# A change to a kernel

A Trainium2 kernel in Tile. Each change is traced through the code before it is run; then its result is given, and at the end why.

## The inputs

From the reference program:

~~~python
D_MODEL = 1024
BATCH = 1
SEQ = 512
DEPTH = 1
CTX_LEN = 256
GRID_W = 64
D_CONV = D_MODEL
CONV_WIDTH = 3
GLA_HEADS = 4
GLA_DK = D_MODEL // (2 * GLA_HEADS)
GLA_DV = D_MODEL // GLA_HEADS
GLA_RANK = 16
GLA_TAU = 16.0
GLA_CHUNK = 64
QK_DIM = GLA_HEADS * GLA_DK
V_DIM = GLA_HEADS * GLA_DV
D_FF = 4 * D_MODEL
N_MOD = 6
RMS_EPS = 1e-6
IN_SPLITS = (D_CONV, D_CONV, D_CONV, QK_DIM, QK_DIM, V_DIM, V_DIM, GLA_RANK, GLA_RANK, D_MODEL, D_MODEL)
N_IN = sum(IN_SPLITS)
kernel_name = "hybrid_shortconv_gla_prefix_dit_block"
_drawn_inputs = setup_inputs
def setup_inputs(seed: int = 0) -> dict:
    key = jax.random.key(seed)
    ks = jax.random.split(key, 24)
    nrm = jax.random.normal
    f32 = jnp.float32
    d = D_MODEL
    return {
        "x": nrm(ks[0], (BATCH, SEQ, d), f32),
        "c": nrm(ks[1], (BATCH, d), f32),
        "ctx": nrm(ks[2], (BATCH, CTX_LEN, d), f32),
        "c_ctx": nrm(ks[3], (d,), f32),
        "w_ada": nrm(ks[4], (DEPTH, d, N_MOD * d), f32) * (0.5 * d ** -0.5),
        "b_ada": nrm(ks[5], (DEPTH, N_MOD * d), f32) * 0.01,
        "g_norm1": 1.0 + 0.01 * nrm(ks[6], (DEPTH, d), f32),
        "w_in": nrm(ks[7], (DEPTH, d, N_IN), f32) * d ** -0.5,
        "b_in": nrm(ks[8], (DEPTH, N_IN), f32) * 0.01,
        "conv_w": nrm(ks[9], (DEPTH, CONV_WIDTH, D_CONV), f32) * CONV_WIDTH ** -0.5,
        "w_conv_out": nrm(ks[10], (DEPTH, D_CONV, d), f32) * D_CONV ** -0.5,
        "w_a2_f": nrm(ks[11], (DEPTH, GLA_RANK, QK_DIM), f32) * GLA_RANK ** -0.5,
        "b_a_f": 1.0 + 0.1 * nrm(ks[12], (DEPTH, QK_DIM), f32),
        "w_a2_b": nrm(ks[13], (DEPTH, GLA_RANK, QK_DIM), f32) * GLA_RANK ** -0.5,
        "b_a_b": 1.0 + 0.1 * nrm(ks[14], (DEPTH, QK_DIM), f32),
        "g_gla_norm": 1.0 + 0.01 * nrm(ks[15], (DEPTH, V_DIM), f32),
        "w_gla_out": nrm(ks[16], (DEPTH, V_DIM, d), f32) * V_DIM ** -0.5,
        "w_o": nrm(ks[17], (DEPTH, d, d), f32) * d ** -0.5,
        "g_norm2": 1.0 + 0.01 * nrm(ks[18], (DEPTH, d), f32),
        "w_up": nrm(ks[19], (DEPTH, d, D_FF), f32) * d ** -0.5,
        "w_down": nrm(ks[20], (DEPTH, D_FF, d), f32) * D_FF ** -0.5,
        "g_final": 1.0 + 0.01 * nrm(ks[21], (d,), f32),
    }
def setup_inputs(seed=0):
    import zlib
    import numpy as np
    out = dict(_drawn_inputs(seed))
    spreads = {}
    factors = {'ctx': 17.419,
     'c_ctx': 25.816,
     'b_ada': 3.232,
     'g_norm1': 21.391,
     'b_in': 23.159,
     'w_a2_f': 5.052,
     'b_a_f': 200.0,
     'w_a2_b': 3.294,
     'b_a_b': 179.631,
     'g_gla_norm': 200.0,
     'g_norm2': 200.0,
     'g_final': 158.323}
    for name, (base, spread) in spreads.items():
        noise = np.random.default_rng([zlib.crc32(name.encode()), seed]).standard_normal(out[name].shape)
        drawn = base * np.exp(spread * noise) if base else spread * noise
        out[name] = __import__('jax').numpy.asarray(drawn.astype(out[name].dtype))
    for name, factor in factors.items():
        out[name] = (out[name] * factor).astype(out[name].dtype)
    return out
~~~

## The kernel

This version passes the check below. Parts that the changes do not touch are left out, as marked.

~~~python
from contextlib import ExitStack
import concourse.bass as bass
import concourse.tile as tile
from concourse import mybir
from concourse._compat import with_exitstack
from concourse.masks import make_identity
F32 = mybir.dt.float32
F32R = mybir.dt.float32r
BF16 = mybir.dt.bfloat16
I32 = mybir.dt.int32
AF = mybir.ActivationFunctionType
ALU = mybir.AluOpType
P = 128
HP = P // 2
D = 1024
SEQ = 512
CTX = 256
KT = D // P
MT = SEQ // P
MC = CTX // P
HEADS = 4
DK = 128
DV = 256
RANK = 16
TAU = 16.0
EPS = 1e-6
GRID_W = 64
D_FF = 4 * D
NFF = D_FF // P
LEVELS = 7
C_XA, C_B, C_C, C_Q, C_K, C_V, C_R = 0, 1024, 2048, 3072, 3584, 4096, 5120
# ... lines 32 to 39 stand in the diff
    es: ExitStack,
    tc: tile.TileContext,
    x, c, ctx, c_ctx, w_ada, b_ada, g_norm1, w_in, b_in, conv_w, w_conv_out,
    w_a2_f, b_a_f, w_a2_b, b_a_b, g_gla_norm, w_gla_out, w_o, g_norm2,
    w_up, w_down, g_final, out,
):
    nc = tc.nc
    x, ctx, w_ada, w_in = x[0], ctx[0], w_ada[0], w_in[0]
    conv_w, w_conv_out, w_gla_out, w_o = conv_w[0], w_conv_out[0], w_gla_out[0], w_o[0]
# ... lines 49 to 57 stand in the diff
            self.engine = engine
        def __getattr__(self, name):
            op = getattr(self.engine, name)
            def traced(*args, **kwargs):
                ins = op(*args, **kwargs)
                if Engine.ordered:
                    tc.keep_in_program_order(ins)
                return ins
            return traced
# ... lines 67 to 74 stand in the diff
    def raw_tile(name):
        return wp.tile([P, 1024], F32, tag="raw", name=name, bufs=NRAW)
    def pinned(ins):
        tc.keep_in_program_order(ins)
    def split(src, hi, lo):
        act.copy(out=hi, in_=src)
        dve.tensor_tensor(out=lo, in0=src, in1=hi.bitcast(F32), op=ALU.subtract)
    def parts_of(name, src):
        got = blk(name + "h", F32R), blk(name + "l", F32R)
        split(src, *got)
        return got
    def weights(name, src):
        raw = raw_tile("r_" + name)
        a, b = src.shape[1], src.shape[2]
        nc.sync.dma_start(out=raw.rearrange("p (a b) -> p a b", a=a), in_=src)
        hi = wp.tile([P, 1024], F32R, tag="hi", name="h_" + name)
# ... lines 91 to 96 stand in the diff
            pe.matmul(ps, l, r, start=False, stop=stop and r is (rl if late else rh))
    def cols(w, c0, n=P):
        return w[:, c0:c0 + n].rearrange("(k p) c -> p k c", p=P)
    def rows(w, k0, c0):
        return w[k0 * P:(k0 + 2) * P, c0:c0 + 512].rearrange("(k p) c -> p k c", p=P)
    def rstd(name, ss, n):
        w = ss.shape[1]
        v = sp.tile([P, w], F32, tag="rs_v", name="v_" + name)
        y = sp.tile([P, w], F32, tag="rs_y", name="y_" + name)
        t = sp.tile([P, w], F32, tag="rs_t", name="t_" + name)
        dve.tensor_scalar(out=v, in0=ss, scalar1=1.0 / n, scalar2=EPS, op0=ALU.mult, op1=ALU.add)
# ... lines 108 to 111 left out
        dve.tensor_scalar(out=t, in0=t, scalar1=-0.5, scalar2=1.5, op0=ALU.mult, op1=ALU.add)
        dve.tensor_tensor(out=y, in0=y, in1=t, op=ALU.mult)
        return y
    def rstd_col(name, first, last, n):
        b, v, y, t = (sp.tile([P, 1], F32, tag="rc_" + i, name=f"{i}_{name}") for i in "bvyt")
        dve.tensor_scalar(out=b, in0=first, scalar1=1.0 / n, scalar2=EPS, op0=ALU.mult, op1=ALU.add)
        act.activation(out=t, in_=last, func=AF.Ln, scale=1.0 / n, bias=b)
        act.activation(out=y, in_=t, func=AF.Exp, scale=-0.5)
        dve.scalar_tensor_tensor(out=v, in0=last, scalar=1.0 / n, in1=b, op0=ALU.mult, op1=ALU.add)
        dve.scalar_tensor_tensor(out=t, in0=y, scalar=y, in1=v, op0=ALU.mult, op1=ALU.mult)
        dve.tensor_scalar(out=t, in0=t, scalar1=-0.5, scalar2=1.5, op0=ALU.mult, op1=ALU.add)
        return y, t
# ... lines 124 to 131 stand in the diff
    def ada_raw(k, q):
        raw = raw_tile(f"wa_{k}_{q}")
        for g in range(2):
            c0 = g * D + k * P
            nc.sync.dma_start(out=raw.rearrange("p (k g m) -> p k g m", k=KT // 2, g=2)[:, :, g, :],
                              in_=w_ada[q * 512:(q + 1) * 512, c0:c0 + P].rearrange("(k p) c -> p k c", p=P))
        return raw
# ... lines 139 to 150 stand in the diff
        return wr
# ... lines 152 to 165 stand in the diff
    vec(nc.gpsimd, vec_a, 16, b_ada)
    vec(nc.gpsimd, vec_a, 64, g_norm1[0])
    vec(nc.gpsimd, vec_a, 72, g_norm2[0])
    vec(nc.gpsimd, vec_a, 80, g_gla_norm[0])
    vec(nc.gpsimd, vec_b, 0, b_in[0:C_LRF])
    vec(nc.gpsimd, vec_b, 48, b_in[C_GA:])
    nc.gpsimd.dma_start(out=vec_b[64:88, :], in_=conv_w.rearrange("t (r q) -> (t r) q", q=P))
    vec(nc.gpsimd, vec_b, 88, b_a_f[0])
    vec(nc.gpsimd, vec_b, 92, b_a_b[0])
    for s, (c0, w) in enumerate(((C_LRF, w_a2_f), (C_LRB, w_a2_b))):
        for i in range(3):
            r0 = 64 * s + 16 * i
            nc.gpsimd.dma_start(out=vec_b[96:97, r0:r0 + 16], in_=b_in[c0:c0 + RANK].unsqueeze(0))
            nc.gpsimd.dma_start(out=a2[r0:r0 + 16, :], in_=w[0])
    nc.sync.dma_start(out=lr_raw, in_=cols(w_in, C_LRF, 2 * RANK))
    col_a = const.tile([P, 88], F32, name="col_a")
    col_b = const.tile([P, 97], F32, name="col_b")
    def ca(i):
        return col_a[:, i:i + 1]
# ... lines 185 to 191 stand in the diff
            dve.scalar_tensor_tensor(out=junk, in0=src, scalar=1.0, in1=src, op0=ALU.mult, op1=ALU.mult, accum_out=dst)
    def scaled(eng, dst, src, scale):
        if eng is act:
            return act.activation(out=dst, in_=src, func=AF.Copy, scale=scale)
        else:
            return dve.tensor_scalar(out=dst, in0=src, scalar1=scale, scalar2=None, op0=ALU.mult)
    def token_sums(toks, ss, m):
        for hf in range(2):
            sum_sq(ss[:, m, hf:hf + 1], toks[m][hf], (act, dve)[hf])
    def token_rstd(name, ss):
        tot = sp.tile([P, ss.shape[1]], F32, tag="rs_s", name="s_" + name)
        dve.tensor_tensor(out=tot, in0=ss[:, :, 0], in1=ss[:, :, 1], op=ALU.add)
        return rstd(name, tot, D)
    def normalized(toks, r, hf, c0=0, c1=512):
# ... lines 206 to 212 left out
    def low_rank_products(ps, h, k0):
        for k in range(k0, k0 + 4):
            g = slice(32 * (k - k0), 32 * (k - k0) + 32)
            pe.matmul(ps[g], lr_raw[:, k, :], h[k], start=k0 == 0, stop=k0 > 0)
    def low_rank_parts(ps, n):
        parts = blk("lrp")[:, 0:n]
        act.copy(out=parts, in_=ps)
        return parts
    def low_rank_sum(parts, n):
        ps = psum("ps_lrs")[:, 0:n]
        pe.matmul(ps, lr_sel, parts, start=True, stop=True)
        return ps
    def constants():
        ps = psum("ps_vb")
        pe.transpose(out=ps[:, 0:97], in_=vec_b, identity=ident[:97, :97])
        dve.tensor_copy(out=col_b, in_=ps[:, 0:97])
        a2h, a2l = blk("a2h", F32R), blk("a2l")
        act.copy(out=a2h, in_=a2)
# ... lines 231 to 238 stand in the diff
    m_01 = const.tile([P, 1], F32, name="m_01")
    m_1, m_2 = row_m[:, 1:2], row_m[:, 2:3]
    a2s = blk("a2s", F32R)
    mod = const.tile([P, KT, 2, 2], F32, name="mod")
    c_hi, c_lo, c_f32, h_f32, wk = [], [], [], [], []
    _, h_hi = big("hh")
    _, h_lo = big("hl")
    def key_weights(k):
        wr = key_raws.pop(k)
        wk.append((blk(f"wkh_{k}", F32R), blk(f"wkl_{k}", F32R)))
        split(wr, *wk[k])
    def mod_products(k):
        psm = psum("ps_mod")
        for kk in range(KT):
            g = slice(32 * (kk % 4), 32 * (kk % 4) + 32)
            w = mod_w[k][kk // 4].rearrange("p (k n) -> p k n", k=KT // 2)
            pe.matmul(psm[g, 0:256], silu_w[:, kk, :], w[:, kk % 4, :], start=kk < 4, stop=kk >= 4)
# ... lines 256 to 262 stand in the diff
        psm = psum("ps_mc")
        for g in range(2):
            pe.matmul(psm[:, 2 * g:2 * g + 2], sm[:, g * P:(g + 1) * P], sel[:, 0:2], start=True, stop=True)
        dve.tensor_scalar(out=mod[:, k, 0, :], in0=psm[:, 0:2], scalar1=ca(16 + k), scalar2=None, op0=ALU.add)
        dve.tensor_scalar(out=mod[:, k, 1, :], in0=psm[:, 2:4], scalar1=ca(24 + k), scalar2=ca(64 + k), op0=ALU.add, op1=ALU.mult)
    def transposed(name, toks, k):
        pst = psum(name)
# ... lines 270 to 272 left out
    def latent_h(k, pst=None):
        pst = pst or transposed("ps_xt", x_tok, k)
        h_f32.append(blk("h_f32"))
        modulated(pst, h_hi[k], h_lo[k], h_f32[k], mod[:, k, 1, 0:1], mod[:, k, 0, 0:1])
    Engine.ordered = True
    dve.tensor_scalar(out=par, in0=par, scalar1=HP - 1, scalar2=None, op0=ALU.bitwise_and)
    dve.tensor_tensor(out=lev, in0=lev, in1=par, op=ALU.bitwise_xor)
    for l in range(LEVELS - 1):
        dve.tensor_scalar(out=masks[:, l, :], in0=lev, scalar1=1 << l, scalar2=None, op0=ALU.is_ge)
    for l in range(LEVELS - 2):
        dve.tensor_tensor(out=masks[:, l, :], in0=masks[:, l, :], in1=masks[:, l + 1, :], op=ALU.subtract)
    dve.tensor_tensor(out=ident2, in0=ident[:, 0:HP], in1=ident[:, HP:P], op=ALU.add)
    dve.tensor_scalar(out=ident2, in0=ident2, scalar1=2.0, scalar2=None, op0=ALU.mult)
    act.copy(out=ones_r, in_=ones)
    tmp_g = const.tile([P, 2, 4], F32, name="tmp_g")
    dve.tensor_reduce(out=tmp_g, in_=ident.rearrange("p (s g r) -> p s g r", s=2, g=4), axis=mybir.AxisListType.X, op=ALU.add)
    dve.tensor_tensor(out=row_m, in0=tmp_g[:, 0, 0:3], in1=tmp_g[:, 1, 0:3], op=ALU.add)
    dve.tensor_tensor(out=m_02, in0=row_m[:, 0:1], in1=row_m[:, 2:3], op=ALU.add)
# ... lines 291 to 297 stand in the diff
                        in_=sel[:, 16 * s:16 * s + 16].unsqueeze(1).to_broadcast([P, 3, RANK]))
    ps = psum("ps_c")
    pe.transpose(out=ps[:, 0:16], in_=vec_a[0:16, :], identity=ident[:16, :16])
    silu_c = const.tile([P, KT, 2], F32, name="silu_c")
    act.activation(out=silu_c, in_=ps[:, 0:16].rearrange("p (s k) -> p k s", s=2), func=AF.Silu)
    dve.tensor_copy(out=silu_w[:, :, 0:2], in_=silu_c)
    mod_w = {0: wa_first}
    pinned(nc.scalar.preload_act_table_set(TABLES))
    ss_x = const.tile([P, MT, 2], F32, name="ss_x")
    for m in range(MT):
        token_sums(x_tok, ss_x, m)
        if m == 2:
            ps = psum("ps_va")
            pe.transpose(out=ps[:, 0:88], in_=vec_a, identity=ident[:88, :88])
# ... lines 312 to 316 left out
    sm = mod_rows(0, psm)
# ... lines 318 to 333 left out
    for k in range(KT):
# ... lines 335 to 351 left out
        for h in range(HEADS):
            if h == 0 and k + 1 < KT:
                sm = mod_rows(k + 1)
            if h == 2 and k + 1 < KT:
                with tc.high_priority(offset=60):
                    mod_cols(k + 1, sm)
                    latent_h(k + 1)
            mm3(ps_k[h], wk[k][0][:, h * P:(h + 1) * P], wk[k][1][:, h * P:(h + 1) * P], h_hi[k], h_lo[k], st, sp_, st)
        mm3(ps_q0, wq[0][:, k, :], wq[1][:, k, :], h_hi[k], h_lo[k], st, sp_)
    class Stream:
        def __init__(self, plan, ahead):
            self.plan, self.ahead = plan, ahead
            self.done, self.used, self.live, self.ready = 0, 0, 0, {}
# ... lines 365 to 371 stand in the diff
            self.used += 1
            self.pump()
            got, w = self.ready.pop(self.used - 1)
            assert got == name, (got, name)
            return w
        def free(self):
            self.live -= 1
            self.pump()
    plan = [("v", rows(w_in, 2 * g, C_V + 512 * hf)) for hf in range(2) for g in range(KT // 2)]
    plan.append(("q", cols(w_in, C_Q + DK)))
    for j in range(KT):
        plan += [("xa", cols(w_in, C_XA + j * P)), ("c", cols(w_in, C_C + j * P)), ("b", cols(w_in, C_B + j * P))]
        if j in (1, 4):
            plan.append(("q", cols(w_in, C_Q + (2 if j == 1 else 3) * DK)))
# ... lines 386 to 393 stand in the diff
        act.activation(out=hi, in_=ps, func=AF.Identity, bias=cb(96))
        dve.tensor_scalar(out=full, in0=ps, scalar1=cb(96), scalar2=None, op0=ALU.add)
        dve.tensor_tensor(out=full, in0=full, in1=hi.bitcast(F32), op=ALU.subtract)
        dve.tensor_scalar(out=full, in0=full, scalar1=m_1, scalar2=None, op0=ALU.mult)
        dve.scalar_tensor_tensor(out=st, in0=hi.bitcast(F32), scalar=m_02, in1=full, op0=ALU.mult, op1=ALU.add)
        return st
    def log_decay(name, st, h, s, dst):
        n = dst.shape[1]
        ps = psum("ps_g" + name)[:, 0:n]
# ... lines 403 to 411 left out
    v_lat = [[None, None] for _ in range(MT)]
    v_ctx = [[None, None] for _ in range(MC)]
    lr_lat = low_rank("l", low_rank_sum(lr_parts, SEQ), SEQ)
    q_t[0] = blk("q_0")
    dve.tensor_scalar(out=q_t[0], in0=ps_q0, scalar1=cb(24), scalar2=float(DK) ** -0.5, op0=ALU.add, op1=ALU.mult)
    for h in range(HEADS):
        k_lat.append(blk(f"k_{h}"))
        act.activation(out=k_lat[h], in_=ps_k[h], func=AF.Identity, bias=cb(28 + h))
    ss_c = const.tile([P, MC, 2], F32, name="ss_c")
    for m in range(MC):
        token_sums(c_tok, ss_c, m)
    r_c = token_rstd("c", ss_c)
    for hf in range(2):
        normalized(c_tok, r_c, hf)
# ... lines 426 to 433 stand in the diff
        s0[h] = blk(f"s0_{h}")
        ls = [blk("cls")[:, 0:CTX] for _ in range(2)]
        w = [blk("cw")[:, 0:CTX] for _ in range(2)]
        for s in range(2):
            log_decay("c", lr_ctx[0], h, s, ls[s])
        dve.memset(w[0][:, CTX - 1:CTX], 0.0)
        dve.memset(w[1][:, 0:1], 0.0)
        yield
        dve.tensor_tensor_scan(out=w[0][:, 0:CTX - 1][:, ::-1], data0=ls[0][:, 1:CTX][:, ::-1],
                                     data1=zero[:, 0:CTX - 1], initial=0.0, op0=ALU.add, op1=ALU.add)
        dve.tensor_tensor_scan(out=w[1][:, 1:CTX], data0=ls[1][:, 0:CTX - 1],
                                     data1=zero[:, 0:CTX - 1], initial=0.0, op0=ALU.add, op1=ALU.add)
# ... lines 446 to 449 left out
        ps = psum("ps_kwt")
# ... lines 451 to 457 left out
        ps = psum("ps_s0")
# ... lines 459 to 462 left out
        act.copy(out=s0[h], in_=ps)
    def scores(name, k, q, off):
        ps = psum(name)[:, 0:MT * HP].rearrange("p (c t) -> p c t", c=MT)
# ... lines 466 to 470 left out
    def values_of(name, vt, h):
        got = []
        for m in range(len(vt)):
            if m % 2 == 0:
                hi, lo = blk(name + "h", F32R), blk(name + "l", F32R)
            ms = slice((m % 2) * DV, (m % 2 + 1) * DV)
# ... lines 477 to 481 left out
    def attention(h):
# ... lines 483 to 497 left out
        ps = scores("ps_sd", kk, q, 0)
# ... lines 499 to 554 left out
        for _ in cst:
# ... lines 556 to 563 left out
        for i in range(MT - 1):
            prev, sb = sb, blk("st")
            ps = psum("ps_st")
            for s in range(2):
                m = orders[s][i]
                cs = slice(s * DV, (s + 1) * DV)
# ... lines 570 to 580 left out
        for m in (1, 2, 0, 3):
            ps = psum("ps_o")[:, 0:DV]
            ms = slice(m * P, (m + 1) * P)
            mm3(ps, *(t[:, ms] for t in sc_p), *vl[m], True, False)
            mm3(ps, *(t[:, ms] for t in lpf_p), *st_p[0][m], False, False)
            mm3(ps, *(t[:, ms] for t in lrb_p), *st_p[1][m], False, True)
            dve.tensor_copy(out=v_of(o_tok, m, h), in_=ps)
            sum_sq(ss[:, m:m + 1], ps, act)
# ... lines 589 to 591 left out
        r = rstd("o", ss, DV)
        for m in range(MT):
            scaled(act, v_of(o_tok, m, h), v_of(o_tok, m, h), r[:, m:m + 1])
        heads_done.append(h)
# ... lines 596 to 602 stand in the diff
            nc.gpsimd.memset(acc[hf], 0.0)
            nc.gpsimd.dma_start(out=acc[hf][0:1, :], in_=b_ada[c0:c0 + 512].unsqueeze(0))
        for k in range(KT):
            wa = raw_tile("wa")
            nc.sync.dma_start(out=wa, in_=w_ada[k * P:(k + 1) * P, i * D:(i + 1) * D])
            for hf in range(2):
                dve.scalar_tensor_tensor(out=acc[hf], in0=wa[:, hf * 512:(hf + 1) * 512], scalar=silu_c[:, k, 0:1],
                                               in1=acc[hf], op0=ALU.mult, op1=ALU.add)
            yield
# ... lines 612 to 618 stand in the diff
        for hf in range(2):
            ps = psum("ps_ar")
            pe.matmul(ps, ones_r, parts[hf][0], start=True, stop=False)
            pe.matmul(ps, ones_r, parts[hf][1], start=False, stop=True)
            act.copy(out=acc[hf], in_=ps)
# ... lines 624 to 627 left out
    sh2 = const.tile([P, KT], F32, name="sh2")
    def second_mods():
        yield from ada_sum(3)
        ps = psum("ps_ac")
        for k in range(KT):
            pe.matmul(ps[:, k:k + 1], ada[3][k // 4][:, (k % 4) * P:(k % 4 + 1) * P], ones[:, 0:1], start=True, stop=True)
# ... lines 634 to 636 left out
        for hf in range(2):
            g2 = blk("g2")
            nc.gpsimd.dma_start(out=g2, in_=g_norm2[0][hf * 512:(hf + 1) * 512].partition_broadcast(P))
            dve.scalar_tensor_tensor(out=ada[4][hf], in0=ada[4][hf], scalar=1.0, in1=g2, op0=ALU.add, op1=ALU.mult)
        yield from ada_rows(2)
    def tiles(name, act, wt):
        ps = psum("ps_" + name)
        for k in range(KT):
            mm3(ps, wt[0][:, k, :], wt[1][:, k, :], act[k][0], act[k][1], k == 0, k == KT - 1)
        return ps
    h_lat = list(zip(h_hi, h_lo))
    def project(name, act=None):
        wt = ws.take(name)
        ps = tiles(name, act or h_lat, wt)
        ws.free()
        return ps
    def context_h():
# ... lines 654 to 660 stand in the diff
            c_f32.append(bf[:, o:o + CTX])
            modulated(pst[:, 0:CTX], c_hi[k], c_lo[k], c_f32[k], mod[:, k, 1, 1:2], mod[:, k, 0, 1:2])
    ya, gate, gb, og = [], [], [], []
    def projections():
        for hf in range(2):
            vb = blk(f"vb_{hf}")
            nc.gpsimd.dma_start(out=vb, in_=b_in[C_V + 512 * hf:C_V + 512 * hf + 512].partition_broadcast(P))
            wv = [ws.take("v") for _ in range(KT // 2)]
            for m in range(MT + MC):
                if hf == 0 and m == 2:
                    context_h()
                if hf == 0 and m == MT:
                    ps = psum("ps_lrc")[:, 0:CTX]
                    for k0 in (0, 4):
                        low_rank_products(ps, c_f32, k0)
                    lr_parts_c = low_rank_parts(ps, CTX)
                    for h in range(HEADS):
                        ps = psum("ps_kc")[:, 0:CTX]
                        for k in range(KT):
                            mm3(ps, wk[k][0][:, h * P:(h + 1) * P], wk[k][1][:, h * P:(h + 1) * P], c_hi[k], c_lo[k], k == 0, k == KT - 1)
                        if h % 2 == 0:
                            kb = blk(f"kc_{h}")
                        k_ctx.append(kb[:, CTX * (h % 2):CTX * (h % 2) + CTX])
                        act.activation(out=k_ctx[h], in_=ps, func=AF.Identity, bias=cb(28 + h))
                        if h == 0:
                            lr_ctx.append(low_rank("c", low_rank_sum(lr_parts_c, CTX), CTX))
                        if h % 2 == 0:
                            yield
                ps = psum("ps_v")
                for k in range(KT):
                    hh, hl = (h_hi[k], h_lo[k]) if m < MT else (c_hi[k], c_lo[k])
                    ms = slice((m % MT) * P, (m % MT + 1) * P)
# ... lines 693 to 699 stand in the diff
        def query(h):
            ps = project("q")
            q_t[h] = blk(f"q_{h}")
            dve.tensor_scalar(out=q_t[h], in0=ps, scalar1=cb(24 + h), scalar2=float(DK) ** -0.5, op0=ALU.add, op1=ALU.mult)
        query(1)
        yield
        for j in range(KT):
            xa = blk("xa")
            ps = project("xa")
            act.activation(out=xa, in_=ps, func=AF.Identity, bias=cb(j))
            yield
            ps = project("c")
            dve.scalar_tensor_tensor(out=xa, in0=ps, scalar=cb(16 + j), in1=xa, op0=ALU.add, op1=ALU.mult)
            t = blk("cv")
            act.activation(out=t, in_=xa, func=AF.Copy, scale=cb(64 + 8 + j))
            u3 = xa.rearrange("p (r w) -> p r w", w=GRID_W)
            t3 = t.rearrange("p (r w) -> p r w", w=GRID_W)
            dve.scalar_tensor_tensor(out=t3[:, :, 1:], in0=u3[:, :, :-1], scalar=cb(64 + j), in1=t3[:, :, 1:], op0=ALU.mult, op1=ALU.add)
            dve.scalar_tensor_tensor(out=t3[:, :, :-1], in0=u3[:, :, 1:], scalar=cb(80 + j), in1=t3[:, :, :-1], op0=ALU.mult, op1=ALU.add)
# ... lines 719 to 725 stand in the diff
                query(2 if j == 1 else 3)
                yield
        for j in range(KT):
            ps = project("ga")
            gate.append(blk("ga"))
# ... lines 731 to 735 left out
        for j in range(KT):
            ps = project("co", ya)
            dve.tensor_tensor(out=gate[j], in0=gate[j], in1=ps, op=ALU.mult)
            yield
    def gates():
        for j in range(KT):
            ps = project("r")
            rg = blk("rg")
            pinned(act.activation(out=rg, in_=ps, func=AF.Silu, bias=cb(40 + j)))
            pst = transposed("ps_ot", o_tok, j)
            dve.scalar_tensor_tensor(out=rg, in0=pst, scalar=ca(80 + j), in1=rg, op0=ALU.mult, op1=ALU.mult)
            og.append((blk(f"ogh_{j}", F32R), blk(f"ogl_{j}", F32R)))
            split(rg, *og[j])
            yield
        for j in range(KT):
            ps = project("gb")
            gb.append(blk("gb"))
            pinned(act.activation(out=gb[j], in_=ps, func=AF.Sigmoid, bias=cb(56 + j)))
            yield
        pinned(nc.scalar.preload_act_table_set(TABLES))
    att, mods = all_attention(), second_mods()
    for i, _ in enumerate(projections()):
        next(att, None)
        if i >= MODS_FROM:
            next(mods, None)
    for _ in att:
        next(mods, None)
    for _ in gates():
        next(mods, None)
    for _ in mods:
        pass
    y = []
    for j in range(KT):
        ps = project("go", og)
        dve.tensor_tensor(out=gb[j], in0=gb[j], in1=ps, op=ALU.mult)
        dve.tensor_tensor(out=gb[j], in0=gate[j], in1=gb[j], op=ALU.add)
        y.append((blk(f"yh_{j}", F32R), blk(f"yl_{j}", F32R)))
        split(gb[j], *y[j])
    x1 = [[None, None] for _ in range(MT)]
    xr = [[None, None] for _ in range(MT)]
    ss2 = const.tile([P, MT, 2], F32, name="ss2")
    for hf in range(2):
        for m in range(MT):
# ... lines 779 to 785 stand in the diff
        x1[m][hf] = t
    ps_y = [psum("ps_y") for _ in range(MT)]
    for g in range(KT // 2):
        wt = ws.take("wo")
        for i in range(2):
            k = 2 * g + i
            for m in range(MT):
                ms = slice(m * P, (m + 1) * P)
                mm3(ps_y[m], y[k][0][:, ms], y[k][1][:, ms], wt[0][:, i, :], wt[1][:, i, :], k == 0, k == KT - 1)
        ws.free()
    _, h2_hi = big("h2h")
    _, h2_lo = big("h2l")
    wo1 = [ws.take("wo") for _ in range(KT // 2)]
    def second_half(m):
        ms = slice(m * P, (m + 1) * P)
        ps = psum("ps_y")
# ... lines 802 to 805 left out
        with tc.high_priority(offset=150):
            residual1(m, 1, ps)
            y_, t_ = rstd_col("n2", ss2[:, m, 0:1], ss2[:, m, 1:2], D)
            dve.tensor_tensor(out=y_, in0=y_, in1=t_, op=ALU.mult)
            xn = []
            for hf in range(2):
                xn.append(blk("xn"))
                dve.scalar_tensor_tensor(out=xn[hf], in0=x1[m][hf], scalar=y_, in1=ada[4][hf], op0=ALU.mult, op1=ALU.mult)
        return xn
    def second_h(m, xn):
        ms = slice(m * P, (m + 1) * P)
        for hf in range(2):
            ps = psum("ps_h2")
            for i in range(4):
                pe.transpose(out=ps[:, i * P:(i + 1) * P], in_=xn[hf][:, i * P:(i + 1) * P], identity=ident)
            for i in range(4):
                k = 4 * hf + i
                hi, lo, bias = h2_hi[k][:, ms], h2_lo[k][:, ms], sh2[:, k:k + 1]
# ... lines 824 to 839 stand in the diff
                residual1(i, 0, ps_y[i])
        xn = second_half(m)
        if m:
            second_h(m - 1, prev)
        prev = xn
    for f in range(EARLY):
# ... lines 846 to 922 stand in the diff
def kernel(**inputs):
    import numpy as _np
    import concourse.bacc as _bacc
    import concourse.tile as _tile
# ... lines 927 to 930 left out
    for name in _INS:
        a = _np.ascontiguousarray(inputs[name])
        arrays[f"in_{name}_dram"] = a
        args.append(nc.dram_tensor(f"in_{name}_dram", a.shape, _mybir.dt.from_np(a.dtype), kind="ExternalInput").ap())
    for i, (shape, dtype) in enumerate(_OUTS):
        dt = _mybir.dt.from_np(_np.dtype(dtype))
        args.append(nc.dram_tensor(f"out_{i}_dram", shape, dt, kind="ExternalOutput").ap())
# ... lines 938 to 940 left out
    got = tuple(r.results[0][f"out_{i}_dram"] for i in range(len(_OUTS)))
    return got[0]
~~~

## The check

Each version is built for the chip and then run in the instruction-level simulator with its race detector on. The run must end, and the outputs must be finite and agree with the reference within bounds. A version can fail by a data race, a semaphore race, a deadlock, NaN or inf, wrong values, a read of memory that it has not written, or a refusal by the build. The simulator fills memory that was never written with NaN and refuses most reads of bytes that still belong to an earlier tile. Tile gives a tile its slot at its first write; tiles of one tag take their slots in the order in which the code first writes them, while other ready work may be reordered; a deadlock over slots is found when the kernel is built.

## Change 1, to the kernel above

~~~diff
--- before.py
+++ after.py
@@ -32,8 +32,10 @@
 C_LRF, C_LRB, C_GA, C_GB = 6144, 6160, 6176, 7200
 NRAW = 4
 NW = 5
-NBLK = 52
+NBLK = 36
+NKEEP = 16
 MODS_FROM = 44
+UP_ORDER = [16 * j + 4 * g + i for g in range(4) for j in range(2) for i in range(4)]
 TABLES = "natural_log_exp_and_others"
 @with_exitstack
 def hybrid_block_kernel(
@@ -49,9 +51,10 @@
     w_up, w_down, b_in, b_ada, out = w_up[0], w_down[0], b_in[0], b_ada[0], out[0]
     const = es.enter_context(tc.tile_pool(name="const", bufs=1))
     wp = es.enter_context(tc.tile_pool(name="wp", bufs=NW))
-    bp = es.enter_context(tc.tile_pool(name="bp", bufs=NBLK))
+    kp = es.enter_context(tc.tile_pool(name="kp", bufs=NKEEP))
     sp = es.enter_context(tc.tile_pool(name="sp", bufs=4))
     pp = es.enter_context(tc.tile_pool(name="pp", bufs=8, space=bass.MemoryType.PSUM))
+    bp = tc.alloc_tile_pool(name="bp", bufs=NBLK)
     class Engine:
         ordered = False
         def __init__(self, engine):
@@ -67,8 +70,10 @@
     act, dve, pe = Engine(nc.scalar), Engine(nc.vector), Engine(nc.tensor)
     def blk(name, dt=F32):
         return bp.tile([P, 512], dt, tag="blk", name=name)
+    def kblk(name, dt=F32):
+        return kp.tile([P, 512], dt, tag="kb", name=name)
     def big(name):
-        t = [bp.tile([P, 4, 512], F32R, tag="big", name=f"{name}_{i}", bufs=4) for i in range(2)]
+        t = [kp.tile([P, 4, 512], F32R, tag="big", name=f"{name}_{i}", bufs=4) for i in range(2)]
         return t, [t[k // 4][:, k % 4, :] for k in range(KT)]
     def psum(name):
         return pp.tile([P, 512], F32, tag="ps", name=name)
@@ -91,6 +96,11 @@
         lo = wp.tile([P, 1024], F32R, tag="lo", name="l_" + name)
         split(raw, hi, lo)
         return hi.rearrange("p (a b) -> p a b", a=a), lo.rearrange("p (a b) -> p a b", a=a)
+    def parted(name, src):
+        hi = wp.tile([P, 1024], F32R, tag="hi", name="h_" + name)
+        lo = wp.tile([P, 1024], F32R, tag="lo", name="l_" + name)
+        split(src, hi, lo)
+        return hi.rearrange("p (a b) -> p a b", a=2), lo.rearrange("p (a b) -> p a b", a=2)
     def mm3(ps, lh, ll, rh, rl, start, stop, late=False):
         pe.matmul(ps, lh, rh, start=start, stop=False)
         for l, r in ((ll, rh), (lh, rl)) if late else ((lh, rl), (ll, rh)):
@@ -124,8 +134,8 @@
     def vec(eng, dst, r0, src):
         n = src.shape[0] // P
         eng.dma_start(out=dst[r0:r0 + n, :], in_=src.rearrange("(r q) -> r q", q=P))
-    vec_a = const.tile([88, P], F32, name="vec_a")
-    vec_b = const.tile([97, P], F32, name="vec_b")
+    vec_a = blk("vec_a")[0:88, 0:P]
+    vec_b = blk("vec_b")[0:97, 0:P]
     tc.keep_in_program_order(nc.scalar.preload_act_table_set("silu_and_others"))
     vec(nc.sync, vec_a, 0, c[0])
     vec(nc.sync, vec_a, 8, c_ctx)
@@ -139,12 +149,12 @@
     wa_first = [ada_raw(0, 0)]
     x_tok = []
     for m in range(MT):
-        t = (blk(f"x_{m}_0"), blk(f"x_{m}_1"))
+        t = (kblk(f"x_{m}_0"), kblk(f"x_{m}_1"))
         for hf in range(2):
             nc.sync.dma_start(out=t[hf], in_=x[m * P:(m + 1) * P, hf * 512:(hf + 1) * 512])
         x_tok.append(t)
     wa_first.append(ada_raw(0, 1))
-    lr_raw = const.tile([P, KT, 2 * RANK], F32, name="lr_raw")
+    lr_raw = blk("lr_raw")[:, 0:KT * 2 * RANK].rearrange("p (k c) -> p k c", k=KT)
     def key_raw(k):
         wr = blk(f"wk_{k}")
         nc.sync.dma_start(out=wr, in_=w_in[k * P:(k + 1) * P, C_K:C_K + 512])
@@ -152,14 +162,14 @@
     key_raws = {0: key_raw(0)}
     ident = const.tile([P, P], F32, name="ident")
     make_identity(nc, ident)
-    lev = const.tile([P, HP], I32, name="lev")
-    par = const.tile([P, HP], I32, name="par")
+    lev = blk("lev", I32)[:, 0:HP]
+    par = blk("par", I32)[:, 0:HP]
     nc.gpsimd.iota(lev, pattern=[[1, HP]], base=0, channel_multiplier=0)
     nc.gpsimd.iota(par, pattern=[[0, HP]], base=0, channel_multiplier=1)
     ones = const.tile([P, P], F32, name="ones")
     nc.gpsimd.memset(ones, 1.0)
     a2 = blk("a2")
-    silu_w = const.tile([P, KT, 32], F32, name="silu_w")
+    silu_w = blk("silu_w")[:, 0:KT * 32].rearrange("p (k c) -> p k c", k=KT)
     tc.keep_in_program_order(nc.vector.memset(silu_w, 0.0))
     nc.gpsimd.memset(a2, 0.0)
     nc.gpsimd.memset(vec_b[96:97, :], 0.0)
@@ -185,7 +195,7 @@
     def cb(i):
         return col_b[:, i:i + 1]
     def sum_sq(dst, src, eng):
-        junk = bp.tile([P, src.shape[1]], BF16, tag="junk", name="junk", bufs=2)
+        junk = kp.tile([P, src.shape[1]], BF16, tag="junk", name="junk", bufs=2)
         if eng is act:
             act.activation(out=junk, in_=src, func=AF.Square, accum_out=dst)
         else:
@@ -231,8 +241,8 @@
         dve.tensor_tensor(out=a2l, in0=a2, in1=a2h.bitcast(F32), op=ALU.subtract)
         dve.tensor_scalar(out=a2l, in0=a2l, scalar1=m_2, scalar2=None, op0=ALU.mult)
         dve.scalar_tensor_tensor(out=a2s, in0=a2h.bitcast(F32), scalar=m_01, in1=a2l, op0=ALU.mult, op1=ALU.add)
-    masks = const.tile([P, LEVELS - 1, HP], I32, name="masks")
-    ident2 = const.tile([P, HP], F32, name="ident2")
+    masks = bp.tile([P, LEVELS - 1, HP], I32, name="masks", bufs=1)
+    ident2 = bp.tile([P, HP], F32, name="ident2", bufs=1)
     ones_r = const.tile([P, P], F32R, name="ones_r")
     row_m = const.tile([P, 3], F32, name="row_m")
     m_02 = const.tile([P, 1], F32, name="m_02")
@@ -256,7 +266,7 @@
         return psm
     def mod_rows(k, psm=None):
         psm = psm or mod_products(k)
-        sm = sp.tile([P, 256], F32, tag="sm", name="sm", bufs=2)
+        sm = bp.tile([P, 256], F32, tag="sm", name="sm", bufs=2)
         act.copy(out=sm, in_=psm[:, 0:256])
         return sm
     def mod_cols(k, sm):
@@ -291,7 +301,7 @@
     dve.tensor_tensor(out=m_01, in0=row_m[:, 0:1], in1=row_m[:, 1:2], op=ALU.add)
     sel = const.tile([P, 32], F32, name="sel")
     dve.tensor_reduce(out=sel, in_=ident.rearrange("p (g c) -> p c g", g=4), axis=mybir.AxisListType.X, op=ALU.add)
-    lr_sel = const.tile([P, P], F32, name="lr_sel")
+    lr_sel = bp.tile([P, P], F32, name="lr_sel", bufs=1)
     dve.memset(lr_sel, 0.0)
     for s in range(2):
         dve.tensor_copy(out=lr_sel[:, 64 * s:64 * s + 48].rearrange("p (i r) -> p i r", i=3),
@@ -365,7 +375,7 @@
         def pump(self):
             while self.done < len(self.plan) and self.live < NW and self.done < self.used + self.ahead:
                 name, src = self.plan[self.done]
-                self.ready[self.done] = (name, weights(name, src))
+                self.ready[self.done] = (name, src() if callable(src) else weights(name, src))
                 self.done += 1
                 self.live += 1
         def take(self, name):
@@ -386,8 +396,8 @@
     for name, w, c0 in (("ga", w_in, C_GA), ("co", w_conv_out, 0), ("r", w_in, C_R), ("gb", w_in, C_GB), ("go", w_gla_out, 0)):
         plan += [(name, cols(w, c0 + j * P)) for j in range(KT)]
     plan += [("wo", rows(w_o, 2 * g, 512 * hf)) for hf in range(2) for g in range(KT // 2)]
-    plan += [("up", cols(w_up, f * P)) for f in range(NFF)]
-    plan += [("dn", w_down[f * P:(f + 1) * P, :].rearrange("p (a b) -> p a b", a=2)) for f in range(NFF)]
+    plan += [("up", cols(w_up, f * P)) for f in UP_ORDER]
+    plan += [("dn", lambda n=n, p=p: down_weights(n, p)) for n in range(7) for p in range(NFF // 4)]
     ws = Stream(plan, 3)
     def low_rank(name, ps, n):
         full, hi, st = blk("lrf_" + name)[:, 0:n], blk("lrh_" + name, F32R)[:, 0:n], blk("lrs_" + name, F32R)[:, 0:n]
@@ -426,8 +436,8 @@
     lr_ctx = []
     def v_of(vt, cc, h):
         return vt[cc][h // 2][:, (h % 2) * DV:(h % 2 + 1) * DV]
-    o_tok = [[blk(f"o_{m}_{hf}") for hf in range(2)] for m in range(MT)]
-    zero = const.tile([P, CTX], F32, name="zero")
+    o_tok = [[kblk(f"o_{m}_{hf}") for hf in range(2)] for m in range(MT)]
+    zero = bp.tile([P, CTX], F32, name="zero", bufs=1)
     nc.gpsimd.memset(zero, 0.0)
     s0 = [None] * HEADS
     def ctx_state(h):
@@ -596,7 +606,7 @@
     heads_done = []
     ada = {}
     def ada_sum(i):
-        acc = (blk("acc0"), blk("acc1"))
+        acc = (kblk("acc0"), kblk("acc1")) if i == 5 else (blk("acc0"), blk("acc1"))
         ada[i] = acc
         for hf in range(2):
             c0 = i * D + hf * 512
@@ -612,7 +622,8 @@
     def ada_rows(i):
         yield from ada_sum(i)
         acc = ada[i]
-        parts = [(blk("ah", F32R), blk("al", F32R)) for _ in range(2)]
+        new = kblk if i == 5 else blk
+        parts = [(new("ah", F32R), new("al", F32R)) for _ in range(2)]
         for hf in range(2):
             split(acc[hf], *parts[hf])
         yield
@@ -654,7 +665,7 @@
         for k in range(KT):
             pst = transposed("ps_ct", c_tok, k)
             if k % 2 == 0:
-                bh, bl, bf = blk(f"ch_{k}", F32R), blk(f"cl_{k}", F32R), blk("c_f32")
+                bh, bl, bf = kblk(f"ch_{k}", F32R), kblk(f"cl_{k}", F32R), blk("c_f32")
             o = CTX * (k % 2)
             c_hi.append(bh[:, o:o + CTX])
             c_lo.append(bl[:, o:o + CTX])
@@ -693,7 +704,7 @@
                     mm3(ps, hh[:, ms], hl[:, ms], wv[k // 2][0][:, k % 2, :], wv[k // 2][1][:, k % 2, :], k == 0, k == KT - 1)
                     if m == MT + MC - 1 and k % 2:
                         ws.free()
-                vt = blk(f"v_{m}_{hf}")
+                vt = (kblk if m < MT else blk)(f"v_{m}_{hf}")
                 dve.tensor_tensor(out=vt, in0=ps, in1=vb, op=ALU.add)
                 (v_lat if m < MT else v_ctx)[m % MT][hf] = vt
                 yield
@@ -719,7 +730,8 @@
             yield
             ps = project("b")
             dve.scalar_tensor_tensor(out=t, in0=ps, scalar=cb(8 + j), in1=t, op0=ALU.add, op1=ALU.mult)
-            ya.append((blk(f"yah_{j}", F32R), blk(f"yal_{j}", F32R)))
+            new = kblk if j in (5, 6) else blk
+            ya.append((new(f"yah_{j}", F32R), new(f"yal_{j}", F32R)))
             split(t, *ya[j])
             yield
             if j in (1, 4):
@@ -779,7 +791,7 @@
             xr[m][hf] = blk("xr")
             nc.sync.dma_start(out=xr[m][hf], in_=x[m * P:(m + 1) * P, hf * 512:(hf + 1) * 512])
     def residual1(m, hf, ps):
-        t = blk(f"x1_{m}_{hf}")
+        t = kblk(f"x1_{m}_{hf}")
         dve.tensor_tensor(out=t, in0=ps, in1=ada[2][hf], op=ALU.mult)
         dve.tensor_tensor(out=t, in0=t, in1=xr[m][hf], op=ALU.add)
         sum_sq(ss2[:, m, hf:hf + 1], t, act)
@@ -824,16 +836,11 @@
                 pt = ps[:, i * P:(i + 1) * P]
                 act.activation(out=hi, in_=pt, func=AF.Identity, bias=bias)
                 dve.scalar_tensor_tensor(out=lo, in0=pt, scalar=bias, in1=hi.bitcast(F32), op0=ALU.add, op1=ALU.subtract)
-    u, EARLY = [], 3
+    EARLY = 3
     early = []
     def up_half(ps, wt, n0):
         for k in range(KT):
             mm3(ps[:, n0:n0 + 256], wt[0][:, k, :], wt[1][:, k, :], h2_hi[k][:, n0:n0 + 256], h2_lo[k][:, n0:n0 + 256], k == 0, k == KT - 1)
-    def relu_sq(f, ps):
-        t = blk(f"u_{f}")
-        act.activation(out=t, in_=ps, func=AF.Relu)
-        act.activation(out=t, in_=t, func=AF.Square)
-        u.append(t)
     for m in range(MT):
         if m == 0:
             for i in range(MT):
@@ -846,77 +853,133 @@
         early.append((psum("ps_u"), ws.take("up")))
         up_half(*early[f], 0)
     second_h(MT - 1, prev)
+    bp.release()
+    mp = es.enter_context(tc.tile_pool(name="mp", bufs=1, reuse_waits="tile"))
+    ug = [None] * (NFF // 4)
+    def relu_sq(f, ps):
+        g, i = f // 4, f % 4
+        if ug[g] is None:
+            ug[g] = mp.tile([P, 2, 4, 256], F32, tag="ug", name=f"ug_{g}", bufs=NFF // 4)
+        t = kblk("relu")
+        act.activation(out=t, in_=ps, func=AF.Relu)
+        act.activation(out=ug[g][:, :, i, :], in_=t.rearrange("p (n c) -> p n c", n=2), func=AF.Square)
     for f in range(EARLY):
         up_half(*early[f], 256)
         ws.free()
         relu_sq(f, early[f][0])
     h2 = list(zip(h2_hi, h2_lo))
     last_mod = ada_rows(5)
+    NG = NFF // 8
+    a_1 = [lambda g=g: ug[g][:, 0] for g in range(NG)]
+    s_1 = [lambda g=g: ug[g][:, 1] for g in range(NG)]
+    a_2 = [lambda g=g: ug[NG + g][:, 0] for g in range(NG)]
+    a_22 = [lambda g=g: ug[NG + g][:, 1] for g in range(NG)]
+    LEFT = (a_2, a_1, s_1, s_1, a_2, s_1, a_22)
+    def left_step(n, g):
+        if n == 2:
+            dve.tensor_tensor(out=s_1[g](), in0=s_1[g](), in1=a_22[g](), op=ALU.subtract)
+        elif n == 3:
+            dve.tensor_tensor(out=s_1[g](), in0=s_1[g](), in1=a_1[g](), op=ALU.subtract)
+        elif n == 4:
+            dve.tensor_tensor(out=a_2[g](), in0=a_2[g](), in1=s_1[g](), op=ALU.add)
+        elif n == 5:
+            dve.scalar_tensor_tensor(out=s_1[g](), in0=s_1[g](), scalar=-1.0, in1=a_22[g](), op0=ALU.mult, op1=ALU.subtract)
+    def left_parts(n, b):
+        src = LEFT[n][b // 2]()[:, 2 * (b % 2):2 * (b % 2) + 2].rearrange("p a b -> p (a b)")
+        got = [mp.tile([P, 512], F32R, tag="ap" + i, name=f"ap{i}_{n}_{b}", bufs=3) for i in "hl"]
+        split(src, *got)
+        return [t.rearrange("p (a m c) -> p a m c", a=2, m=2) for t in got]
+    t_big = [kp.tile([P, 4, 512], F32, tag="big", name=f"t_{i}", bufs=4) for i in range(4)]
+    t_raw = [t_big[p // 2][:, 2 * (p % 2):2 * (p % 2) + 2, :] for p in range(8)]
+    def quarter(j, hf, p):
+        return rows(w_down, 16 * j + 2 * p, 512 * hf)
+    def added(dst, src):
+        nc.gpsimd.dma_start(out=dst, in_=src, accum_op=ALU.add)
+    def down_weights(n, p):
+        flat = t_raw[p].rearrange("p a b -> p (a b)")
+        if n in (0, 4, 5):
+            raw = raw_tile(f"r_dn{n}")
+            r3 = raw.rearrange("p (a b) -> p a b", a=2)
+            nc.sync.dma_start(out=r3, in_=quarter(*{0: (1, 0), 4: (1, 1), 5: (0, 1)}[n], p))
+            if n == 5:
+                added(r3, quarter(1, 1, p))
+            return parted("dn", raw)
+        if n == 1:
+            nc.sync.dma_start(out=t_raw[p], in_=quarter(0, 0, p))
+        else:
+            added(t_raw[p], quarter(*{2: (0, 1), 3: (1, 1), 6: (1, 0)}[n], p))
+        return parted("dn", flat)
+    for f in UP_ORDER[EARLY:]:
+        relu_sq(f, project("up", h2))
+        next(last_mod, None)
+        if f >= NFF // 2 and f % 4 == 3:
+            left_step(2, f // 4 - NG)
     gf = []
     for hf in range(2):
-        gf.append(blk(f"gf_{hf}"))
+        gf.append(kblk(f"gf_{hf}"))
         nc.gpsimd.dma_start(out=gf[hf], in_=g_final[hf * 512:(hf + 1) * 512].partition_broadcast(P))
-    def u_split(f):
-        s = (blk("uh", F32R), blk("ul", F32R))
-        split(u[f], *s)
-        return s
-    us = {}
-    for f in range(EARLY, NFF):
-        relu_sq(f, project("up", h2))
-        next(last_mod, None)
-        if f >= NFF - 2:
-            us[f - NFF + 2] = u_split(f - NFF + 2)
-    TAIL = 4
-    ps_d = [[psum("ps_d") for _ in range(2)] for _ in range(MT)]
-    def down(f, m, hf, wt):
-        ms = slice(m * P, (m + 1) * P)
-        mm3(ps_d[m][hf], us[f][0][:, ms], us[f][1][:, ms], wt[0][:, hf, :], wt[1][:, hf, :], f == 0, f == NFF - 1)
-    for f in range(NFF - TAIL):
-        us[f + 2] = u_split(f + 2)
-        wt = ws.take("dn")
-        for m in range(MT):
-            for hf in range(2):
-                down(f, m, hf, wt)
-        ws.free()
-    wd = []
-    for f in range(NFF - TAIL, NFF):
-        if f + 2 < NFF:
-            us[f + 2] = u_split(f + 2)
-        wd.append(ws.take("dn"))
     ss3 = const.tile([P, MT, 3], F32, name="ss3")
-    for m in range(MT):
-        ms, last = slice(m * P, (m + 1) * P), m == MT - 1
-        pieces = [(0, 0, 512), (1, 0, 256), (1, 256, 512)] if last else [(0, 0, 512), (1, 0, 512)]
-        tmp = [blk("x2_tmp") for _ in range(2)]
-        for i, (hf, c0, c1) in enumerate(pieces):
-            cs = slice(c0, c1)
-            ps, x2, tt = ps_d[m][hf][:, cs], x1[m][hf][:, cs], tmp[hf][:, cs]
-            if i == 2:
-                dve.tensor_tensor(out=tt, in0=ps, in1=ada[5][hf][:, cs], op=ALU.mult)
-                dve.tensor_tensor(out=x2, in0=x2, in1=tt, op=ALU.add)
-                ps = psum("ps_e")[:, cs]
-            for f, wt in zip(range(NFF - TAIL, NFF), wd):
-                mm3(ps, us[f][0][:, ms], us[f][1][:, ms], wt[0][:, hf, cs], wt[1][:, hf, cs], i == 2 and f == NFF - TAIL, f == NFF - 1)
-            with tc.high_priority(offset=100 if last else 0):
-                dve.tensor_tensor(out=tt, in0=ps, in1=ada[5][hf][:, cs], op=ALU.mult)
-                dve.tensor_tensor(out=x2, in0=x2, in1=tt, op=ALU.add)
-                sum_sq(ss3[:, m, i:i + 1], x2, act)
-                if last and i == 1:
-                    dve.tensor_tensor(out=ss3[:, m, 0:1], in0=ss3[:, m, 0:1], in1=ss3[:, m, 1:2], op=ALU.add)
-            if m >= MT - 2:
-                (dve if i == 2 else nc.gpsimd).tensor_tensor(out=tt, in0=x2, in1=gf[hf][:, cs], op=ALU.mult)
-        with tc.high_priority(offset=100 if last else 0):
-            y3, t3 = rstd_col("n3", ss3[:, m, 0:1], ss3[:, m, i:i + 1], D)
-            if not last:
-                dve.tensor_tensor(out=y3, in0=y3, in1=t3, op=ALU.mult)
+    def product(n, ps, first, last, parts, upto=16):
+        for b in range(2 * NG):
+            if b % 2 == 0 and 2 <= n < 5:
+                left_step(n + 1, b // 2)
+            lp = parts.pop(0)
+            nxt = (n, b + 2) if b + 2 < 2 * NG else (n + 1, b + 2 - 2 * NG)
+            wt = ws.take("dn")
+            for i in range(2):
+                for m in range(2):
+                    mm3(ps[m], lp[0][:, i, m, :], lp[1][:, i, m, :], wt[0][:, i, :], wt[1][:, i, :], first and b + i == 0, last and b == 2 * NG - 1 and i == 1)
+            ws.free()
+            if nxt[0] < 7:
+                parts.append(left_parts(*nxt))
+    def pair(name):
+        return [psum(name) for _ in range(2)]
+    def add_to(m, hf, src):
+        t = kblk("x2_tmp")
+        dve.tensor_tensor(out=t, in0=src, in1=ada[5][hf], op=ALU.mult)
+        dve.tensor_tensor(out=x1[m][hf], in0=x1[m][hf], in1=t, op=ALU.add)
+    def finished(m):
         for hf in range(2):
-            if last:
-                dve.tensor_scalar(out=tmp[hf], in0=tmp[hf], scalar1=y3, scalar2=t3, op0=ALU.mult, op1=ALU.mult)
-            elif m == MT - 2:
-                scaled(act, tmp[hf], tmp[hf], y3)
-            else:
-                dve.scalar_tensor_tensor(out=tmp[hf], in0=x1[m][hf], scalar=y3, in1=gf[hf], op0=ALU.mult, op1=ALU.mult)
-            (nc.sync, act)[hf].dma_start(out=out[m * P:(m + 1) * P, hf * 512:(hf + 1) * 512], in_=tmp[hf])
+            sum_sq(ss3[:, m, hf:hf + 1], x1[m][hf], act)
+        y3, t3 = rstd_col("n3", ss3[:, m, 0:1], ss3[:, m, 1:2], D)
+        dve.tensor_tensor(out=y3, in0=y3, in1=t3, op=ALU.mult)
+        for hf in range(2):
+            dve.scalar_tensor_tensor(out=x1[m][hf], in0=x1[m][hf], scalar=y3, in1=gf[hf], op0=ALU.mult, op1=ALU.mult)
+            (nc.sync, act)[hf].dma_start(out=out[m * P:(m + 1) * P, hf * 512:(hf + 1) * 512], in_=x1[m][hf])
+    parts = [left_parts(0, 0), left_parts(0, 1)]
+    ps_b = pair("ps_db")
+    product(0, ps_b, True, True, parts)
+    ps_a = pair("ps_da")
+    product(1, ps_a, True, True, parts)
+    for m in range(2):
+        add_to(m, 0, ps_b[m])
+        add_to(m, 0, ps_a[m])
+    ps_c = pair("ps_dc")
+    product(2, ps_c, True, True, parts)
+    q = []
+    for m in range(2):
+        q.append(kblk("q"))
+        act.copy(out=q[m], in_=ps_c[m])
+    product(3, ps_a, False, True, parts)
+    for m in range(2):
+        t = mp.tile([P, 512], F32, tag="tmp", name="w", bufs=1)
+        dve.tensor_tensor(out=t, in0=q[m], in1=ps_a[m], op=ALU.subtract)
+        add_to(m, 1, t)
+    ps_b = pair("ps_db")
+    product(4, ps_b, True, True, parts)
+    for m in range(2):
+        add_to(m, 1, ps_b[m])
+        finished(m)
+    product(5, ps_a, False, True, parts)
+    for m in range(2):
+        dve.tensor_tensor(out=q[m], in0=q[m], in1=ps_a[m], op=ALU.subtract)
+        add_to(2 + m, 1, q[m])
+        add_to(2 + m, 0, ps_a[m])
+    ps_d = pair("ps_dd")
+    product(6, ps_d, True, True, parts)
+    for m in range(2):
+        add_to(2 + m, 0, ps_d[m])
+        finished(2 + m)
 _INS = ['x', 'c', 'ctx', 'c_ctx', 'w_ada', 'b_ada', 'g_norm1', 'w_in', 'b_in', 'conv_w', 'w_conv_out',
         'w_a2_f', 'b_a_f', 'w_a2_b', 'b_a_b', 'g_gla_norm', 'w_gla_out', 'w_o', 'g_norm2', 'w_up', 'w_down', 'g_final']
 _OUTS = [((1, 512, 1024), 'float32')]
~~~

### Trace

1. The hunks, in order.
- `NBLK` goes 52→36; `NKEEP = 16` and `UP_ORDER` are new.
- Pool `kp` (tags `kb`, `big`, `junk`) is new; `bp` is allocated last.
- `parted` splits a source into `hi`/`lo`.
- `vec_a`, `vec_b`, `lr_raw`, `lev`, `par`, `silu_w` move to `blk`; `x_tok` to `kb`.
- `masks`, `ident2`, `sm`, `lr_sel`, `zero` move to `bp`.
- `pump` accepts callables; the plan ends with 56 `dn` entries.
- `o_tok`, `ada[5]` and its parts, `ch`/`cl`, latent `v`, `ya[5:7]` and `x1` move to `kb`.
- `bp.release()`, then pool `mp` (`ug`, `aph`, `apl`, `tmp`).
- The down projection becomes seven block products with accumulating DMAs.

2. SBUF bytes per partition. `wp`: (4+5+5)×4096 = 57344. `kp`: 32768+32768+2048 = 67584. `bp`: 73728+1536+256+2048+512+1024 = 79104. `mp`: 65536+12288+2048 = 79872. The larger phase is 57344+67584+79872 = 204800. The printed `const` tiles add about 2900 bytes and `sp` about 1000 with padding, giving roughly 208700. The Trainium skill, "SBUF — State Buffer", gives about 208 KiB usable, 212992 bytes. About 4 KiB remains.

3. Is a `bp` tile used after `bp.release()`? `relu_sq` uses `kblk`; `ada_sum(5)` and `ada_rows(5)` choose `kblk`; `gf`, `q`, `x2_tmp`, `junk` are in `kp`; `sh2`, `silu_c`, `ones_r` stay in `const`. `ada[2]`, `ada[4]`, `xr` and `xn` are last used before the release. Lines 624 to 627 are left out. On `reuse_waits="tile"` the Trainium skill does not say.

4. Up order. `UP_ORDER` runs 0,1,2,3,16..19,4..7,20..23 and ends 28..31. The first three entries are 0,1,2, so `relu_sq(f, early[f][0])` labels them correctly. `left_step(2, 0)` fires at f=19, when `ug[0]` and `ug[4]` are complete; at f=31 it takes g=3, with `ug[3]` and `ug[7]` complete. `down_weights` is defined before the loop whose last takes pump the first `dn`.

5. Indices. `ug[g][:, n, i]` is token half n of chunk 4g+i. `left_parts(n, b)` takes chunks 4(b//2)+2(b%2)+i = 2b+i; `quarter(j, hf, p)` takes row blocks 16j+2p+i, with p = b. For b=5, i=1 both give 11. The sides match.

6. Algebra, with A11=`a_1`, A21=`s_1`, A12=`a_2`, A22=`a_22`.
- P0 = A12·B21 and P1 = A11·B11; their sum goes to `x1[m][0]`, which is C11.
- P2 = (A21−A22)(B11+B12) = `q`.
- With S = A21−A22−A11, P3 = S(B11+B12+B22), and `ps_a` = P1+P3.
- P4 = (A12+S)B22. Then q − ps_a + P4 = A11B12 + A12B22 = C12.
- Step 5 gives −S−A22 = A11−A21, times B12+B22. `ps_a` becomes A21B11 − A22(B11+B12+B22).
- q − ps_a = A21B12 + A22B22 = C22.
- P6 = A22(B11+B12+B22+B21), and ps_a + P6 = A21B11 + A22B21 = C21.
All four blocks are exact; the extra additions cost a few fp32 roundings.

7. Do the in-place `left_step` updates overtake the splits? At the head of trip b, `parts` already holds b and b+1. At b=0 of product 2, parts 0 and 1 (g=0) are traced before `left_step(3, 0)`; at b=6, parts 6 and 7 before `left_step(3, 3)`. `left_parts(3, 0)` is traced at the end of b=6, after its step. Tile records these read-then-write pairs on `ug`. The tags `aph`/`apl` hold two pending parts plus `lp`, and the append follows the matmuls: 3 of 3 slots.

8. Accumulating DMAs. `added` issues from `nc.gpsimd`, fp32 to fp32, which the Trainium skill, "DMA: Bandwidth & Descriptors", requires for accumulation. The page warns that a shared queue does not order such transfers. `t_raw[p]` is first written by the n=1 load, read by `parted`, then accumulated at n=2, 3, 6; each is a traced write to the same tile, so Tile places the waits. For n=5 the sync load writes `r3` before the add. The four `big` slots hold `h2_hi`/`h2_lo` until the last up matmul; the n=1 load is pumped near the end of product 0, later than that.

9. PSUM. At most `ps_b`, `ps_a`, `ps_c` are live: 6 of 8 banks. `first and b + i == 0` starts each of the two banks once. Products 3 and 5 continue `ps_a` with `start=False` after a stop and after vector reads. The Trainium skill, "PSUM — Partial Sum Buffer", states that the last flag changes nothing and that the bits stay set until the next first matmul on that bank; `ps_a` keeps its banks, so the sums add. Every new vector op has at most one PSUM input: `q[m]` is copied to SBUF first.

10. Tag `kb`, 16 slots. `x_tok` takes 8 and frees after the transposes. Then come `v_0_0`, `v_1_0`, 8 `ch`/`cl`, two more `v`, and four `v` of hf=1: 16, until the m=5, hf=1 matmuls free the 8. Where attention first writes `o_tok` relative to that is in lines left out. Later, 8 `v` + 4 `o` + 4 `ya` = 16, and the second four `o` follow heads 0 and 1, the readers of the hf=0 values. In the tail, `x1` 8 + acc 2 + parts 4 + `relu` = 15, then 8+2+`gf` 2+`q` 2+`x2_tmp` = 15.

11. Tag `blk`, 36 slots. After `gates()`: `gate` 8 + `og` 16 + `gb` 8 + `ada[2]`, `ada[4]` 4 = 36. The add for j=0 frees `gate[0]`, which `yh_0` takes. `yl_0` needs a slot while `gb[0]` is still its input. The j=1 projection and add take no `blk` slot and free `gate[1]`, provided they may run ahead. That needs `Engine.ordered` to be off; the reset is not printed, though the explicit `pinned(act.activation(...))` calls in `gates()` would be redundant with it on. The chain continues to j=7, where `og` frees. Afterwards `y` 16 + `xr` 8 + 4 + `xn` 4 = 32. The peaks during attention cannot be formed from the printed lines.

12. Moved reads. `vec_a[0:88, 0:P]`, `vec_b[0:97, 0:P]`, `lr_raw`, `silu_w`, `lev` and `par` are written and read through the same views, so the unwritten rest of each block is untouched. Column 2 of `ss3` is never read.

13. Weighing. No printed line gives a certain fault. The possible ones, in order: a slot deadlock on `blk` or `kb`, both counted full (steps 10, 11); a refusal or race around the release of `bp`; rounding growth. The riskiest new access is the resumed accumulation into `ps_a`, closed by `product(1, ps_a, True, True, parts)` setting the bits on banks that no later start touches. The forecast is a pass, with deadlock the main alternative.

Verdict before the run: it passes the check (chance of passing: 54 in 100).

### Result

The version deadlocked.

~~~text
DeadlockException: Deadlock detected!
Tile al_5143 (needed by I-5147, InstTensorTensor from kernel.py::65) is waiting for a slot of tag 'blk' of pool 'bp' (bufs=36); all of that tag's slots are held by acc0_4306, acc0_4830, acc1_4307, acc1_4831, ah_5142, ga_3474, ga_3533, ga_3614, ga_3678, ga_3749, ga_3823, ga_3896, ga_3955, gb_4918, gb_4955, gb_4992, gb_5029, gb_5066, gb_5103, gb_5140, ogh_0_4530, ogh_1_4577, ogh_2_4624, ogh_3_4671, ogh_4_4718, ogh_5_4769, ogh_6_4820, ogh_7_4879, ogl_0_4531, ogl_1_4578, ogl_2_4625, ogl_3_4672, ogl_4_4719, ogl_5_4770, ogl_6_4821, ogl_7_4880.
Tile h_go_5268 (needed by I-5270, InstTensorCopy from kernel.py::65) is waiting for a slot of tag 'hi' of pool 'wp' (bufs=5); all of that tag's slots are held by h_go_5074, h_go_5111, h_go_5152, h_go_5194, h_go_5231.
Tile r_wo_5414 (needed by I-5415, InstDMACopy from kernel.py::94) is waiting for a slot of tag 'raw' of pool 'wp' (bufs=4); all of that tag's slots are held by r_go_5266, r_go_5303, r_go_5340, r_wo_5377.
If the tiles on a line above must be live at the same time, raise bufs= for their tag or give some of them another tag.
  line 1001, in kernel: with _tile.TileContext(nc) as tc:
~~~

## Trying a fix

`al_5143`, a part made by `ada_rows(2)`, finds all 36 `blk` slots of `bp` held: 8 `ga`, 16 `ogh`/`ogl`, 7 `gb`, four `acc` tiles (`ada[4]` and `ada[2]`) and `ah_5142`. The holders wait for the output projection: `gate` and `gb` are read by the `go` loop, and `og` by its products. Finishing `gates()` and `ada_rows(2)` together needs 8+16+8+4+4 = 40 slots. Step 11 counted 36, leaving out the four parts. `NBLK = 36` set it off, with `new = kblk if i == 5 else blk`. The `hi` and `raw` waits follow. A repair must take at least four tiles off `blk`. `kb` suits: attention has ended and `o_tok` frees during `gates()`. Moving the two accumulators too leaves two slots for `yh_0` and `yl_0`, where 36 would again be exactly full.

~~~diff
--- before.py
+++ after.py
@@ -607,5 +607,5 @@
     ada = {}
     def ada_sum(i):
-        acc = (kblk("acc0"), kblk("acc1")) if i == 5 else (blk("acc0"), blk("acc1"))
+        acc = (kblk("acc0"), kblk("acc1")) if i in (2, 5) else (blk("acc0"), blk("acc1"))
         ada[i] = acc
         for hf in range(2):
@@ -623,5 +623,5 @@
         yield from ada_sum(i)
         acc = ada[i]
-        new = kblk if i == 5 else blk
+        new = kblk if i in (2, 5) else blk
         parts = [(new("ah", F32R), new("al", F32R)) for _ in range(2)]
         for hf in range(2):
~~~

The `blk` peak becomes 8+16+8+2 = 34 of 36. On `kb`, `o_tok` 8, accumulators 2 and parts 4 make 14 of 16 once attention has finished; later `x1` 8 and `ada[2]` 2 make 10, before `relu` and `ada[5]`. Neither pool grows, so the space total stands. The build stopped before the tail was settled, so a fault around the release of `bp`, the accumulating DMAs or the resumed `ps_a` may still show. A pass is somewhat likelier. Chance of passing: 66 in 100.

The patched version stopped with an error in the simulator.

~~~text
RuntimeError: I-7749: start=False matmul into ps_da_7383 outside an open accumulation group in that PSUM bank (none started, already stopped, or the data belongs to another group): missing start=True?
~~~

### A second try, on top of the first

The build now completes, so the slot deadlock is gone; it hid a second fault. I-7749 is a `start=False` matmul into `ps_da_7383`. `product(1, ps_a, True, True, parts)` stops the group on its last matmul; `product(3, ps_a, False, True, parts)` then passes `first` false, so no matmul of it starts one. `product(5, ps_a, False, True, parts)` has the same slip. Step 9 argued from the hardware bits, but the simulator also demands an open group. This repair gives every product a group of its own. Separate groups need no vector read of an open group. A stored running sum would fill `kb`: 8+2+2+2+2 = 16, leaving none for `x2_tmp`. So `ps_a`, product 3 and product 5 are each added to `x1[2 + m][0]` and subtracted from `q`.

~~~diff
--- before.py
+++ after.py
@@ -955,4 +955,5 @@
         add_to(m, 0, ps_b[m])
         add_to(m, 0, ps_a[m])
+        add_to(2 + m, 0, ps_a[m])
     ps_c = pair("ps_dc")
     product(2, ps_c, True, True, parts)
@@ -961,9 +962,11 @@
         q.append(kblk("q"))
         act.copy(out=q[m], in_=ps_c[m])
-    product(3, ps_a, False, True, parts)
+        dve.tensor_tensor(out=q[m], in0=q[m], in1=ps_a[m], op=ALU.subtract)
+    ps_a = pair("ps_da")
+    product(3, ps_a, True, True, parts)
     for m in range(2):
-        t = mp.tile([P, 512], F32, tag="tmp", name="w", bufs=1)
-        dve.tensor_tensor(out=t, in0=q[m], in1=ps_a[m], op=ALU.subtract)
-        add_to(m, 1, t)
+        dve.tensor_tensor(out=q[m], in0=q[m], in1=ps_a[m], op=ALU.subtract)
+        add_to(m, 1, q[m])
+        add_to(2 + m, 0, ps_a[m])
     ps_b = pair("ps_db")
     product(4, ps_b, True, True, parts)
@@ -971,5 +974,6 @@
         add_to(m, 1, ps_b[m])
         finished(m)
-    product(5, ps_a, False, True, parts)
+    ps_a = pair("ps_da")
+    product(5, ps_a, True, True, parts)
     for m in range(2):
         dve.tensor_tensor(out=q[m], in0=q[m], in1=ps_a[m], op=ALU.subtract)
~~~

All seven products now start and stop their own groups. `q` becomes P2−P1−P3, then also −P5; `x1[2 + m][0]` gathers P1+P3+P5+P6, so the four blocks keep their values. Each vector op has one PSUM input, the eight banks rotate, `kb` keeps at most two `x2_tmp` beside 14 tiles, and `tmp` disappears from `mp`. Rounding moves slightly. The accumulating DMAs and the final comparison are still unproved, yet no fault shows in them. Chance of passing: 80 in 100.

The patched version passed the check.

Both messages are gone. No run separates the moved `acc` pair from the moved parts, and the patched version was not run on a chip. The patch cures both faults for the check. Given up is the sum kept in `ps_a`, for more vector additions. "Needs 8+16+8+4+4 = 40" and "must take at least four" overstate: with 7 `gb` it is 39, and the eighth can wait for the parts, so three would clear this wait. Whether `yh_0` and `yl_0` would then find slots rests on lines left out and was not run.

## Why change 1 failed

The check has tiles of one tag first written in code order, so `al` comes before the eighth `gb` and every `yh` and `yl`. `NBLK = 52` had room for this peak.

The second rule is the simulator's: a `start=False` matmul written as `mm3` writes it needs an accumulation group still open in its bank. The old down projection obeyed it: it started each `ps_d` group at `f == 0` and continued none after its stop at `f == NFF - 1`. This refusal does not show that the resumed sum would be wrong on a chip: the bits behave as step 9 says, and the second patch meets the simulator's rule.

On a chip. The build stops while the instructions are being ordered, so no program exists and nothing reaches a chip.

The trace in hindsight. Step 11 counted `blk` "After `gates()`" and so assumed that the four `ah`/`al` parts were gone. The printed `for _ in gates(): next(mods, None)` lets them be requested inside the `gb` loop. It then found a full tag and escaped it by assuming that later work "may run ahead", resting on an unprinted reset of `Engine.ordered`. Step 13 ranked slot deadlock first among possible faults yet forecast a pass. Its riskiest access, the resumed accumulation of step 9, was refused once the deadlock was gone: the step asked what the bits of the chip would do, and the check also asks whether a group is open.

To carry over. When `bufs` of a shared tag is cut in a kernel that interleaves generators with `next(...)`, count the tag at the interleaved point, including the temporaries of the background generator, not only at phase ends. A count equal to `bufs` before those temporaries is a deadlock when, as here, the work that would free a slot has to come after them and cannot be reordered ahead. Check also that every `start=False` matmul written as `mm3` writes it finds its group still open under the rules of the check.
